# A change to a kernel

A Trainium2 kernel in raw Bass. Each change is traced through the code before it is run; then its result is given, and at the end why.

## The inputs

From the reference program:

~~~python
D_MODEL = 1024
BATCH = 1
SEQ = 512
DEPTH = 1
CHUNK = 64
Q_BLOCK = 128
ROPE_THETA = 10000.0
EPS = 1e-6
GN_EPS = 1e-5
NEG_BIG = -1e30
A_HEADS = 8
A_HEAD_DIM = 64
IDX_HEADS = 8
IDX_DIM = 64
TOPK_MAX = 256
A_WIDTH = A_HEADS * A_HEAD_DIM
R_HEADS = 4
R_QK_DIM = 128
R_V_DIM = 256
R_WIDTH = R_HEADS * R_V_DIM
D_FF = 2816
PLE_DIM = 256
IN_SPLITS = (
    A_HEADS * A_HEAD_DIM,
    A_HEAD_DIM,
    A_HEAD_DIM,
    IDX_HEADS * IDX_DIM,
    IDX_DIM,
    IDX_HEADS,
    R_HEADS * R_QK_DIM,
    R_HEADS * R_QK_DIM,
    R_HEADS * R_V_DIM,
    R_HEADS * R_V_DIM,
    D_MODEL,
    D_MODEL,
)
IN_WIDTH = sum(IN_SPLITS)
N_MIXERS = 4
NORM_EPS = 1e-6
GLA_HEADS = 4
GLA_DK = D_MODEL // 2
GLA_DV = D_MODEL
GLA_RANK = 16
GLA_TAU = 16.0
GLA_CHUNK = 64
GLA_IN = 2 * GLA_DK + 2 * GLA_DV + GLA_RANK
RWKV_HEAD = 64
RWKV_HEADS = D_MODEL // RWKV_HEAD
RWKV_DECAY_RANK = 64
RWKV_A_RANK = 64
RWKV_GATE_RANK = 128
RWKV_GN_EPS = 64e-5
RWKV_SHIFT_MIXES = 6
SB_HEADS = 16
def setup_inputs(seed=0):
    out = dict(first_inputs(seed))
    for name, value in second_inputs(seed + 1).items():
        if name != "x":
            out[name + "_2"] = value
    return out
def setup_inputs(seed=0):
    import zlib
    import numpy as np
    out = dict(_drawn_inputs(seed))
    spreads = {}
    factors = {'ffn1_norm': 3.48,
     'ret_gn': 4.979,
     'ffn2_norm': 3.613,
     'ple_norm': 31.231,
     'l0_gla_out_norm_2': 5.097,
     'l0_norm2_2': 4.155,
     'l0_ffn_conv_b_2': 4.284,
     'final_norm_2': 8.376}
    for name, (base, spread) in spreads.items():
        noise = np.random.default_rng([zlib.crc32(name.encode()), seed]).standard_normal(out[name].shape)
        drawn = base * np.exp(spread * noise) if base else spread * noise
        out[name] = jnp.asarray(drawn.astype(out[name].dtype))
    for name, factor in factors.items():
        out[name] = (out[name] * factor).astype(out[name].dtype)
    return out
~~~

## The kernel

This version passes the check below. Parts that the changes do not touch are left out, as marked.

~~~python
from contextlib import ExitStack
import numpy as np
import concourse.bass as bass
from concourse import mybir
F32 = mybir.dt.float32
F32R = mybir.dt.float32r
I32 = mybir.dt.int32
ALU = mybir.AluOpType
ACT = mybir.ActivationFunctionType
AX_X = mybir.AxisListType.X
P = 128
S = 512
NT = S // P
D = 1024
KD = D // P
FF = 2816
KF = FF // P
CHUNK = 64
TOPK = min(256, S // 4)
TOPK_STEPS = 8
A_HEADS, A_DIM = 8, 64
AVW = A_DIM + A_HEADS
RVA = 256 + AVW
GVA = 256 + 16
R_HEADS, R_QK, R_V = 4, 128, 256
G_HEADS, G_DK, G_DV, G_RANK, G_TAU = 4, 128, 256, 16, 16.0
PLE = 256
NORM_EPS, GN_EPS = 1e-6, 1e-5
NEG_BIG = -1e30
# ... lines 30 to 35 stand in the diff
SLAB = 8 * P
DOWN_SLABS = 3
DOWN_LAST = (KF - 2 * 8) * P
TWO_PI = 2.0 * np.pi
PI_A = 6.28125
PI_B = float(np.float32(np.floor((TWO_PI - PI_A) * 2 ** 21) / 2 ** 21))
PI_C = float(np.float32(TWO_PI - PI_A - PI_B))
PI_MAX = 3.1415925
VECTORS = [("ffn1_norm", KD), ("mix_norm", KD), ("ret_gn", KD), ("ffn2_norm", KD), ("ple_norm", KD),
           ("final_norm", KD), ("l0_norm1", KD), ("gla_out_norm", KD), ("l0_norm2", KD), ("final_norm_2", KD),
           ("b_alpha", 4), ("conv_w0", 2 * KF), ("conv_w1", 2 * KF), ("conv_w2", 2 * KF), ("conv_b", 2 * KF)]
COL = {name: sum(n for _, n in VECTORS[:i]) for i, (name, _) in enumerate(VECTORS)}
NCOLS = sum(n for _, n in VECTORS)
C_ID, C_MASK, C_INV_A, C_INV_R, C_SGN_A, C_SGN_R, NCONST = 0, P, P + CHUNK, P + CHUNK + 1, P + CHUNK + 2, P + CHUNK + 3, P + CHUNK + 4
MIX = [("rg", 0, 0), ("kk",), ("iq", 0), ("rot", "kk"), ("iq", 1), ("rot", "iq", 0), ("iq", 2), ("rot", "iq", 1), ("iq", 3),
       ("rot", "iq", 2), ("rot", "iq", 3), ("rq", 0), ("rk", 0), ("rot", "rq", 0), ("rg", 0, 1), ("rot", "rk", 0), ("rva", 0),
       ("index", 3, 0), ("index", 3, 1), ("index", 3, 2), ("index", 3, 3), ("topk", 3, 0), ("rq", 1), ("rscore", 0, 0),
       ("rscore", 0, 1), ("rscore", 0, 2), ("rscore", 0, 3), ("topk", 3, 1), ("index", 2, 0), ("ry", 0), ("rk", 1), ("rsq", 0),
       ("topk", 3, 2), ("rg", 1, 0), ("rsum", 0), ("rot", "rq", 1), ("rfin", 0), ("rot", "rk", 1), ("rg", 1, 1), ("topk", 3, 3),
       ("index", 2, 1), ("topk", 3, 4), ("rlo", 0), ("rv", 1), ("rq", 2), ("rscore", 1, 0), ("rscore", 1, 1), ("rscore", 1, 2),
       ("rscore", 1, 3), ("topk", 3, 5), ("rk", 2), ("index", 2, 2), ("ry", 1), ("rsq", 1), ("topk", 3, 6), ("rg", 2, 0),
       ("rsum", 1), ("rot", "rq", 2), ("topk", 3, 7), ("rg", 2, 1), ("rfin", 1), ("rot", "rk", 2), ("rv", 2), ("index", 2, 3),
       ("topk", 2, 0), ("rlo", 1), ("rq", 3), ("rscore", 2, 0), ("rscore", 2, 1), ("rscore", 2, 2), ("rscore", 2, 3),
       ("index", 1, 0), ("topk", 2, 1), ("rk", 3), ("ry", 2), ("rsq", 2), ("index", 1, 1), ("topk", 2, 2), ("topk", 2, 3),
       ("rg", 3, 0), ("index", 1, 2), ("rg", 3, 1), ("rsum", 2), ("rot", "rq", 3), ("topk", 2, 4), ("index", 1, 3), ("rfin", 2),
       ("rot", "rk", 3), ("topk", 2, 5), ("aq", 0), ("rv", 3), ("rot", "aq", 0), ("topk", 2, 6), ("rlo", 2), ("aq", 1),
       ("rscore", 3, 0), ("rscore", 3, 1), ("rscore", 3, 2), ("rscore", 3, 3), ("topk", 2, 7), ("aq", 2), ("ry", 3), ("rsq", 3),
       ("rot", "aq", 1), ("topk", 1, 0), ("aq", 3), ("rsum", 3), ("rot", "aq", 2), ("rfin", 3), ("gb", 0), ("gate", "gb", 0),
       ("rot", "aq", 3), ("rlo", 3), ("gate", "ga", 0), ("topk", 1, 1), ("ga", 0), ("logits", 3, 0), ("logits", 3, 1),
       ("logits", 3, 2), ("logits", 3, 3), ("topk", 1, 2), ("topk", 1, 3), ("topk", 1, 4), ("wb", 0), ("logits", 0, 0),
       ("logits", 0, 1), ("logits", 0, 2), ("logits", 0, 3), ("topk", 1, 5), ("probs", 3), ("gb", 1), ("turn", 3, 0),
       ("turn", 3, 1), ("pv", 3, 0), ("turn", 3, 2), ("pv", 3, 1), ("turn", 3, 3), ("pv", 3, 2), ("attend", 3),
       ("gate", "gb", 1), ("wb", 1), ("logits", 2, 0), ("logits", 2, 1), ("logits", 2, 2), ("logits", 2, 3), ("topk", 1, 6),
       ("topk", 1, 7), ("probs", 0), ("gb", 2), ("turn", 0, 0), ("attend", 0), ("gate", "gb", 2), ("probs", 2), ("wb", 2),
       ("turn", 2, 0), ("turn", 2, 1), ("pv", 2, 0), ("turn", 2, 2), ("pv", 2, 1), ("attend", 2), ("logits", 1, 0),
       ("logits", 1, 1), ("logits", 1, 2), ("logits", 1, 3), ("probs", 1), ("gb", 3), ("turn", 1, 0), ("turn", 1, 1),
       ("pv", 1, 0), ("attend", 1), ("gate", "gb", 3), ("wb", 3), ("wa", 0), ("gwa", 0), ("mg", 0), ("ga", 1),
       ("gate", "ga", 1), ("gwa", 1), ("mg", 1), ("ga", 2), ("gate", "ga", 2), ("wa", 2), ("gwa", 2), ("mg", 2), ("ga", 3),
       ("gate", "ga", 3), ("gwa", 3), ("mg", 3), ("gb", 4), ("gate", "gb", 4), ("wb", 4), ("ga", 4), ("gate", "ga", 4),
       ("wa", 4), ("gwa", 4), ("mg", 4), ("gb", 5), ("gate", "gb", 5), ("wb", 5), ("ga", 5), ("gate", "ga", 5), ("gwa", 5),
       ("mg", 5), ("gb", 6), ("gate", "gb", 6), ("wb", 6), ("ga", 6), ("gate", "ga", 6), ("wa", 6), ("gwa", 6), ("mg", 6),
       ("gb", 7), ("gate", "gb", 7), ("wb", 7), ("ga", 7), ("gate", "ga", 7), ("gwa", 7), ("mg", 7), ("wout", 0), ("wout", 1),
       ("wout", 2), ("wout", 3), ("wout", 4), ("wout", 5), ("wout", 6), ("wout", 7)]
PLE_STEPS = [("pgate", 0), ("pgate", 1), ("pproj", 0), ("pproj", 1)] + [("pgate", m) for m in range(2, KD)]
GLA = [("gva", 0), ("gk", 0), ("alpha",), ("gq", 0), ("cum", 0), ("gpre", 0), ("cum", 1), ("cum", 2), ("gv", 1), ("cum", 3), ("gsc", 0),
       ("res", 0), ("gk", 1), ("gkv", 0), ("gq", 1), ("gout", 0), ("gpre", 1), ("gv", 2), ("gsc", 1), ("res", 1),
       ("gk", 2), ("gkv", 1), ("gq", 2), ("gout", 1), ("gn", 0), ("gpre", 2), ("gv", 3), ("gsc", 2), ("res", 2),
       ("gk", 3), ("gkv", 2), ("gq", 3), ("gout", 2), ("gn", 1), ("gpre", 3), ("gr", 0), ("gr", 1), ("gt", 0),
       ("gsc", 3), ("gt", 1), ("gr", 2), ("gkv", 3), ("gr", 3), ("gout", 3), ("gn", 2), ("gt", 2), ("gt", 3),
       ("gr", 4), ("res", 3), ("gr", 5), ("gn", 3), ("gt", 4), ("gt", 5), ("gr", 6), ("gt", 6), ("gr", 7),
       ("gt", 7)]
GLA += [("gwout", m) for m in range(KD)]
PROJECTS = {"rva": (3, 4), "rv": (2, 2), "rg": (1, 1), "kk": (1, 1), "iq": (1, 1), "rq": (1, 1), "rk": (1, 1),
            "aq": (1, 1), "attend": (0, 1), "wa": (1, 2), "ga": (1, 1), "gb": (1, 1), "wb": (1, 1), "wout": (1, 1),
            "pgate": (1, 1), "pproj": (1, 4), "gva": (3, 4), "alpha": (0, 4), "gk": (1, 1), "gq": (1, 1),
            "gv": (2, 2), "gr": (1, 1), "gout": (0, 2), "gwout": (1, 1)}
GATES = ("rg", "ga", "gb", "pgate", "gr")
ROPE = ("kk", "iq", "aq", "rq", "rk")
class Plan:
    def __init__(self):
        self.slabs = self.tiles = self.mids = 0
        self.release = []
        self.width = []
        self.first = {}
    def up(self, name):
        self.first[name] = (self.slabs, self.tiles)
        for _ in range(2 * KF):
            self.tiles += 1
            self.release.append(("tile", self.tiles))
            self.width.append(SLAB)
        self.slabs += 2 * KF
    def down(self, name):
        self.first[name] = (self.slabs, self.tiles)
        for _ in range(KD):
            self.tiles += 1
            for s in range(DOWN_SLABS - 1):
                self.mids += 1
                self.release.append(("mid", self.mids))
                self.width.append(SLAB)
            self.release.append(("tile", self.tiles))
# ... lines 116 to 118 left out
        self.first[name] = (self.slabs, self.tiles)
# ... lines 120 to 127 left out
def layer_program(nc, A, out):
    plan = Plan()
# ... lines 130 to 137 left out
    plan.down("down3")
    N = plan.slabs
    with ExitStack() as ctx:
        def sb(name, shape, dt=F32, on=ctx):
            return on.enter_context(nc.sbuf_tensor(name, shape, dt))
        def sem(name):
            return ctx.enter_context(nc.semaphore(name))
        w_raw = sb("w_raw", [P, RING, SLAB])
        w_hi = sb("w_hi", [P, RING, SLAB], F32R)
        w_lo = sb("w_lo", [P, RING, SLAB], F32R)
        h = sb("h", [P, KD, S])
        u_hi = sb("u_hi", [P, KD, S], F32R)
# ... lines 150 to 154 left out
        ones = sb("ones", [P, P])
# ... lines 156 to 222 left out
        acc = ctx.enter_context(nc.psum_tensor("acc", [P, BANKS, S], F32))
        aux = ctx.enter_context(nc.psum_tensor("aux", [P, 4, S], F32))
# ... lines 225 to 237 left out
        tile_done = sem("tile_done")
# ... lines 239 to 241 left out
        sq_ready = sem("sq_ready")
        sq_added = sem("sq_added")
# ... lines 244 to 357 left out
        def blk(b):
            return slice(b * P, (b + 1) * P)
# ... lines 360 to 363 left out
        def _(sp):
# ... lines 365 to 404 left out
            sp.wait_ge(tile_done, plan.first["mix"][1])
# ... lines 406 to 429 left out
            sp.wait_ge(tile_done, plan.first["ple"][1])
# ... lines 431 to 439 left out
            load_down("down3", A["w_down3"])
# ... lines 441 to 454 left out
        def _(pool):
            pool.memset(ones[:, :], 1.0).then_inc(consts_set, 1)
            pool.memset(eps[:, 0:1], NORM_EPS).then_inc(consts_set, 1)
            pool.memset(eps[:, 1:2], GN_EPS).then_inc(consts_set, 1)
            def lo_part(slot, width, count):
                pool.wait_ge(hi_ready, count)
                for at in range(0, width, SLAB // 2):
                    part = slice(at, min(at + SLAB // 2, width))
                    ins = pool.tensor_tensor(w_lo[:, slot, part], w_raw[:, slot, part], w_hi[:, slot, part].bitcast(F32), ALU.subtract)
# ... lines 464 to 519 left out
            lo_run(at("gla") + 3, at("down3"))
            lo_down(at("down3"))
# ... lines 522 to 526 left out
        def _(act):
# ... lines 528 to 533 left out
            def split_slabs(upto):
                while done[0] < min(upto, N):
                    n = done[0]
                    used = None
                    if n >= RING:
                        kind, count = plan.release[n - RING]
                        used = (tile_done if kind == "tile" else slab_used, count)
                    hi_part(n % RING, plan.width[n], load_count(n), used)
                    done[0] += 1
            def norm_chunk(k, c, gain, tile=None):
                if tile is not None:
                    act.wait_ge(tile_freed, tile + 1)
                if gain is not None:
                    act.activation(u_hi[:, c, :], h[:, c, :], ACT.Copy, scale=gain).then_inc(u_hi_ready, 1)
# ... lines 548 to 557 left out
            def ffn_up(f, name):
# ... lines 559 to 567 left out
                with act.Fori(0, rounds - 1) as i:
                    for b in range(2):
                        def ahead(j):
                            n = n0 + RING + j
                            hi_part(n % RING, SLAB, i * 16 + load_count(n), (tile_done, i * 4 + (t0 + j + 1)))
# ... lines 573 to 577 left out
            def conv_up(f, name):
# ... lines 579 to 601 left out
                with act.Fori(0, rounds) as i:
                    for p in (1, 2):
                        def ahead(j):
                            n = n0 + RING + j
                            hi_part(n % RING, SLAB, i * 16 + load_count(n), (tile_done, i * 4 + (t0 + j + 1)))
# ... lines 607 to 615 left out
            def ffn_down(name, k, gain):
                n0, t0 = plan.first[name]
                for m in range(KD):
                    if m < KD - 1:
                        split_slabs(n0 + DOWN_SLABS * (m + 1) + RING)
                    if name == "down3" and m == KD - 1:
# ... lines 622 to 651 left out
            for c in range(KD):
                act.wait_ge(x_loaded[c], 16)
                act.activation(u_hi[:, c, :], h[:, c, :], ACT.Copy, scale=col("ffn1_norm", c)).then_inc(u_hi_ready, 1)
# ... lines 655 to 665 left out
            for step in MIX:
# ... lines 667 to 710 left out
                elif kind == "attend":
                    b = step[1]
                    act.wait_ge(tile_done, t + 1)
                    act.activation(ya_hi[:, :, blk(b)], acc[:, t % BANKS, :].rearrange("p (c q) -> p c q", c=4), ACT.Copy).then_inc(split_hi, 1)
# ... lines 715 to 727 left out
            def gla_hi(c):
# ... lines 729 to 731 left out
                act.activation(u_hi[:, c, :], h[:, c, :], ACT.Copy, scale=small[:, 48 + c:49 + c]).then_inc(u_hi_ready, 1)
# ... lines 733 to 760 left out
            for step in GLA:
# ... lines 762 to 765 left out
                if kind == "alpha":
# ... lines 767 to 772 left out
                    for c in range(G_HEADS):
                        act.wait_ge(al_ln, G_HEADS + c + 1)
                        act.activation(al_tmp[c], al_tmp[c], ACT.Ln, bias=ones[:, 0:1]).then_inc(al_ln, 1)
# ... lines 776 to 811 left out
            ffn_down("down3", 6, lambda m: None)
            for part in range(2):
                if part:
                    last_squares(1, plan.first["down3"][1] + KD - 1)
# ... lines 816 to 821 left out
        def _(dve):
# ... lines 823 to 838 left out
            def u_lo_chunk(k, c, gain):
                dve.wait_ge(u_hi_ready, KD * k + c + 1)
                dve.scalar_tensor_tensor(u_lo[:, c, :], h[:, c, :], gain, u_hi[:, c, :].bitcast(F32),
# ... lines 842 to 872 left out
            def ffn_up(f, name):
                t0 = plan.first[name][1]
                with dve.Fori(0, KF // 2) as i:
                    for b in range(2):
                        dve.wait_ge(tile_done, i * 4 + (t0 + 2 * b + 1))
                        dve.tensor_tensor(gate_t[:, b, :], acc[:, (t0 + 2 * b) % BANKS, :], rstd[:, :], ALU.mult).then_inc(tile_freed, 1)
                        dve.wait_ge(tile_done, i * 4 + (t0 + 2 * b + 2))
                        dve.tensor_tensor(up_t[:, b, :], acc[:, (t0 + 2 * b + 1) % BANKS, :], rstd[:, :], ALU.mult).then_inc(tile_freed, 1)
# ... lines 881 to 886 left out
            def conv_up(f, name):
# ... lines 888 to 892 left out
                def evict(part, i2, p):
                    c = 2 * p + part
                    dve.wait_ge(tile_done, i2 * 2 + (t0 + c + 1))
                    if p:
                        dve.wait_ge(conv_done, i2 * 2 + (c - 1))
                    dve.tensor_tensor((z_gate, z_up)[part][:, 2:2 + S], acc[:, (t0 + c) % BANKS, :], rstd[:, :], ALU.mult).then_inc(tile_freed, 1)
# ... lines 899 to 945 left out
            def last_chunk(part):
                t = plan.first["down3"][1] + KD - 1 + part
                tok = slice(part * HALF, (part + 1) * HALF)
                dve.wait_ge(tile_done, t + 1)
                dve.scalar_tensor_tensor(h[:, KD - 1, tok], acc[:, t % BANKS, 0:HALF], 1.0, h[:, KD - 1, tok],
# ... lines 951 to 963 left out
            def scaled(c, part):
                tok = slice(part * HALF, (part + 1) * HALF)
                spread_out = acc[:, (plan.first["down3"][1] + KD + 1 + part) % BANKS, 0:HALF]
# ... lines 967 to 970 left out
            def ffn_down(name, k, gain, half):
                t0 = plan.first[name][1]
                for m in range(KD):
                    if name == "down3" and m == KD - 1:
                        break
                    dve.wait_ge(tile_done, t0 + m + 1)
                    dve.scalar_tensor_tensor(h[:, m, :], acc[:, (t0 + m) % BANKS, :], half, h[:, m, :],
# ... lines 978 to 997 left out
            for step in MIX:
                kind = step[0]
                n, t = plan.first[step]
                bank = acc[:, t % BANKS, :]
                if kind in PROJECTS:
                    dve.wait_ge(tile_done, t + 1)
                if kind == "rva":
                    for tt in range(NT):
                        bank = acc[:, (t + tt) % BANKS, :]
                        dve.wait_ge(tile_done, t + tt + 1)
# ... lines 1008 to 1016 left out
                elif kind == "rv":
                    v = rv[:, step[1] % 2, :, :]
                    for i in range(2):
                        dve.wait_ge(tile_done, t + i + 1)
                        part = v[:, 2 * i:2 * i + 2, :]
                        dve.tensor_tensor(part, acc[:, (t + i) % BANKS, :].rearrange("p (a b) -> p a b", a=2),
# ... lines 1023 to 1054 left out
                elif kind == "topk":
# ... lines 1056 to 1061 left out
                    for _ in range(TOPK // 8 // TOPK_STEPS):
# ... lines 1063 to 1121 left out
                elif kind == "attend":
                    b = step[1]
                    dve.wait_ge(split_hi, nth(split_steps, (step, 0)) + 1)
                    dve.tensor_tensor(ya_lo[:, :, blk(b)], bank.rearrange("p (c q) -> p c q", c=4), ya_hi[:, :, blk(b)].bitcast(F32),
                                      ALU.subtract).then_inc(tile_freed, 1)
                elif kind == "wa":
                    if step[1]:
                        dve.wait_ge(split_ready, nth(lo_steps, (("mg", step[1] - 1), 0)) + 1)
                    for i in range(2):
                        dve.wait_ge(tile_done, t + i + 1)
                        dve.tensor_copy(gate_t[:, i, :], acc[:, (t + i) % BANKS, :]).then_inc(tile_freed, 1)
# ... lines 1133 to 1171 left out
            def gla_lo(c):
                dve.wait_ge(u_hi_ready, KD * 4 + c + 1)
                dve.scalar_tensor_tensor(u_lo[:, c, :], h[:, c, :], small[:, 48 + c:49 + c], u_hi[:, c, :].bitcast(F32),
# ... lines 1175 to 1185 left out
            for step in PLE_STEPS:
                n, t = plan.first[step]
                if step[0] == "pgate":
# ... lines 1189 to 1192 left out
                    dve.wait_ge(tile_done, t + 1)
                    dve.tensor_tensor(gate_t[:, m % 2, :], acc[:, t % BANKS, :], rstd[:, :], ALU.mult).then_inc(tile_freed, 1)
# ... lines 1195 to 1200 left out
                else:
                    for i in range(4):
                        dve.wait_ge(tile_done, t + i + 1)
                        dve.tensor_copy(proj[:, 4 * step[1] + i, :], acc[:, (t + i) % BANKS, :]).then_inc(tile_freed, 1)
# ... lines 1205 to 1223 left out
            for step in GLA:
                kind = step[0]
                n, t = plan.first[step]
                bank = acc[:, t % BANKS, :]
                if kind in PROJECTS:
                    dve.wait_ge(tile_done, t + 1)
                if kind == "gva":
                    for tt in range(NT):
                        bank = acc[:, (t + tt) % BANKS, :]
# ... lines 1233 to 1235 left out
                        dve.wait_ge(tile_done, t + tt + 1)
# ... lines 1237 to 1242 left out
                elif kind == "alpha":
                    for c in range(G_HEADS):
                        dve.wait_ge(tile_done, t + c + 1)
                        dve.tensor_scalar(gcum[:, c, :], acc[:, (t + c) % BANKS, :], col("b_alpha", c), None, ALU.add).then_inc(tile_freed, 1)
# ... lines 1247 to 1261 left out
                elif kind == "gv":
                    for i in range(2):
                        dve.wait_ge(tile_done, t + i + 1)
                        dve.tensor_tensor(gvt[:, step[1] % 2, 2 * i:2 * i + 2, :], acc[:, (t + i) % BANKS, :].rearrange("p (a b) -> p a b", a=2),
# ... lines 1266 to 1298 left out
                elif kind == "gout":
                    r = step[1]
                    for i in range(2):
                        dve.wait_ge(tile_done, t + i + 1)
                        dve.tensor_copy(go[:, r, 2 * i:2 * i + 2, :], acc[:, (t + i) % BANKS, :].rearrange("p (a b) -> p a b", a=2)).then_inc(tile_freed, 1)
# ... lines 1304 to 1328 left out
            ffn_down("down3", 6, lambda m: None, 1.0)
# ... lines 1330 to 1343 left out
        def _(pe):
# ... lines 1345 to 1348 left out
            def slabs_ready(n):
                pe.wait_ge(lo_ready, n + 1)
            def free_bank(t):
                if t >= BANKS:
                    pe.wait_ge(tile_freed, t - BANKS + 1)
                return acc[:, t % BANKS, :]
            def mm3(o, w, x_hi, x_lo, first, last):
                slot, columns = w
                pe.matmul(o, w_lo[:, slot, columns], x_hi, start=first, stop=False)
                pe.matmul(o, w_hi[:, slot, columns], x_lo, start=False, stop=False)
                return pe.matmul(o, w_hi[:, slot, columns], x_hi, start=False, stop=last)
            def sums(k):
                pe.wait_ge(sq_added, SQ[k + 1])
                claim(0)
                if k in SPREAD:
                    for i, total in enumerate((ssum, ssum2) if k == 4 else (ssum,)):
                        for tt in range(NT):
                            last = pe.matmul(aux[:, 0, i * NT + tt:i * NT + tt + 1], total[:, blk(tt)], ones[:, 0:1], start=True, stop=True)
                else:
                    last = pe.matmul(aux[:, 0, :], ones[:, :], ssum[:, :], start=True, stop=True)
                last.then_inc(stat_done, 1)
                for bank in range(3):
                    free_when[bank] = (rstd_ready, k + 1)
            def spread(k):
                pe.wait_ge(diag_ready, SPREAD.index(k) + 1)
                for i in range(2 if k == 4 else 1):
                    last = pe.matmul(aux[:, 1 + i, :], ones[:, :], sq[:, i, :], start=True, stop=True)
                last.then_inc(rstd_spread, 1)
            def fm_tile(t, blocks, x_hi, x_lo, ready=None, between=None, used=None, at=6):
                o = free_bank(t)
                seen = None
                for k, (n, b) in enumerate(blocks):
                    if n != seen:
                        slabs_ready(n)
                        seen = n
                    if ready is not None:
                        pe.wait_ge(*ready(k))
                    if between is not None and k == at:
                        between()
                    last = mm3(o, (n % RING, blk(b)), x_hi[:, k, :], x_lo[:, k, :], k == 0, k == len(blocks) - 1)
                    if used is not None and k < KD - 1:
                        last.then_inc(used, 1)
                last.then_inc(tile_done, 1)
            def final_sums(part):
                pe.wait_ge(sq_ready, SQ[7] + part)
                for tt in (2 * part, 2 * part + 1):
                    last = pe.matmul(aux[:, tt, 0:1], sq[:, 1, blk(tt)], ones[:, 0:1], start=False, stop=True)
                last.then_inc(stat_done, 1)
            def final_spread(part):
                tok = slice(part * HALF, (part + 1) * HALF)
                pe.wait_ge(out_diag, part + 1)
                o = acc[:, (plan.first["down3"][1] + KD + 1 + part) % BANKS, 0:HALF]
                pe.matmul(o, ones[:, :], diag[:, tok], start=True, stop=True).then_inc(out_spread, 1)
                if part:
                    pe.matmul(aux[:, 1, HALF:S], ones[:, :], diag[:, tok], start=True, stop=True).then_inc(out_spread, 1)
            def last_down(f, name):
                n0, t0 = plan.first[name]
                for m in range(KD - 1):
                    o = free_bank(t0 + m)
                    for k in range(KF):
                        n = n0 + DOWN_SLABS * m + k // 8
                        slabs_ready(n)
                        if m == 0 and (k == 0 or k >= KF - 4):
                            pe.wait_ge(hid_ready, HIDDEN[f] - KF + max(k + 1, KF - 4))
                        last = mm3(o, (n % RING, blk(k % 8)), hid_hi[:, k, :], hid_lo[:, k, :], k == 0, k == KF - 1)
                        if k % 8 == 7:
                            last.then_inc(slab_used, 1)
                    last.then_inc(tile_done, 1)
                for part in range(2):
                    tok = slice(part * HALF, (part + 1) * HALF)
                    o = free_bank(t0 + KD - 1 + part)[:, 0:HALF]
                    for k in range(KF):
                        n = n0 + DOWN_SLABS * (KD - 1) + k // 8
                        slabs_ready(n)
                        if part == 0 and k == 14:
                            pe.wait_ge(sq_added, SQ[7] - 1)
                            for tt in range(NT):
                                pe.matmul(aux[:, tt, 0:1], ssum[:, blk(tt)], ones[:, 0:1], start=True, stop=False)
                        if part == 1 and k == 4:
                            final_sums(0)
                        if part == 1 and k == 14:
                            final_spread(0)
# ... lines 1431 to 1436 stand in the diff
                    if tt % per_tile == 0:
                        free_bank(t + tt // per_tile)
                    if between is not None and tt in between:
                        between[tt]()
                    o = acc[:, (t + tt // per_tile) % BANKS, (tt % per_tile) * width:(tt % per_tile + 1) * width]
                    for k in range(KD):
                        slot = (n + k // per_slab) % RING
                        columns = slice((k % per_slab) * width, (k % per_slab + 1) * width)
                        slabs_ready(n + k // per_slab)
                        pe.matmul(o, u_lo[:, k, blk(tt)], w_hi[:, slot, columns], start=k == 0, stop=False)
                        pe.matmul(o, u_hi[:, k, blk(tt)], w_lo[:, slot, columns], start=False, stop=False)
                        last = pe.matmul(o, u_hi[:, k, blk(tt)], w_hi[:, slot, columns], start=False, stop=k == KD - 1)
# ... lines 1449 to 1464 stand in the diff
                    pe.matmul(acc[:, 1, :], w_hi[:, 1, blk(c)], u_lo[:, c, :], start=False, stop=False)
                slabs_ready(1)
                for c in range(KD):
                    last = pe.matmul(acc[:, 1, :], w_lo[:, 1, blk(c)], u_hi[:, c, :], start=False, stop=c == KD - 1)
                last.then_inc(tile_done, 1)
            def ffn_up(k, name):
                n0, t0 = plan.first[name]
                if k == 0:
                    first_tiles()
                for j in range(2 if k == 0 else 0, RING):
                    fm_tile(t0 + j, [(n0 + j, b) for b in range(KD)], u_hi, u_lo, (lambda c: (u_ready, KD * k + c + 1)) if j == 0 else None,
                            {2: lambda: sums(0), 3: lambda: spread(0)}.get(j) if k == 0 else None, None, {2: 5, 3: 2}.get(j))
                    if k and j == 0:
                        sums(k)
                with pe.Fori(1, 2 * KF // RING) as i:
                    for j in range(RING):
                        pe.wait_ge(lo_ready, i * RING + (n0 + j + 1))
                        pe.wait_ge(tile_freed, i * RING + (t0 + j - BANKS + 1))
                        for b in range(KD):
                            last = mm3(acc[:, (t0 + j) % BANKS, :], ((n0 + j) % RING, blk(b)), u_hi[:, b, :], u_lo[:, b, :], b == 0, b == KD - 1)
                        last.then_inc(tile_done, 1)
            def ffn_down(f, name):
                n0, t0 = plan.first[name]
                with pe.Fori(0, 2) as i:
                    for m in range(4):
                        o = acc[:, (t0 + m) % BANKS, :]
                        pe.wait_ge(tile_freed, i * 4 + (t0 + m - BANKS + 1))
                        for k in range(KF):
                            j = DOWN_SLABS * m + k // 8
                            if k % 8 == 0:
                                pe.wait_ge(lo_ready, i * (4 * DOWN_SLABS) + (n0 + j + 1))
                            if k == 0 or k >= KF - 4:
                                pe.wait_ge(hid_ready, HIDDEN[f] - KF + max(k + 1, KF - 4))
                            last = mm3(o, ((n0 + j) % RING, blk(k % 8)), hid_hi[:, k, :], hid_lo[:, k, :], k == 0, k == KF - 1)
                            if k % 8 == 7:
                                last.then_inc(slab_used, 1)
# ... lines 1501 to 1506 stand in the diff
            def mix_tile(step, upto):
                kind = step[0]
                n, t = plan.first[step]
                first, made[step] = made.get(step, 0), upto
                if kind == "rv":
                    token_tiles(t, n, R_V, 2, 4, None, (first // 2, upto // 2))
                    return
                if kind == "rva":
                    for c in range(first, upto):
                        slot, columns = (n + c // 3) % RING, slice(c % 3 * RVA, (c % 3 + 1) * RVA)
                        slabs_ready(n + c // 3)
                        for tt in range(NT):
                            if c == 0:
                                free_bank(t + tt)
                            o = acc[:, (t + tt) % BANKS, 0:RVA]
                            pe.matmul(o, u_lo[:, c, blk(tt)], w_hi[:, slot, columns], start=c == 0, stop=False)
                            pe.matmul(o, u_hi[:, c, blk(tt)], w_lo[:, slot, columns], start=False, stop=False)
                            last = pe.matmul(o, u_hi[:, c, blk(tt)], w_hi[:, slot, columns], start=False, stop=c == KD - 1)
                            if c == KD - 1:
                                last.then_inc(tile_done, 1)
                    return
                if kind == "wa":
                    for i in range(first // 4, upto // 4):
                        fm_tile(t + i, [(n, 4 * i + b) for b in range(4)], ya_hi, ya_lo)
                    return
                x_hi, x_lo = {"wb": (yr_hi, yr_lo), "wout": (mg_hi, mg_lo)}.get(kind, (u_hi, u_lo))
                o = free_bank(t)
                slabs_ready(n)
                for c in range(first, upto):
                    if step == ("kk",) and c == 6:
                        spread(1)
                    if step == ("wout", 0):
                        pe.wait_ge(split_ready, nth(lo_steps, (("mg", c), 0)) + 1)
                    last = mm3(o, (n % RING, blk(c)), x_hi[:, c, :], x_lo[:, c, :], c == 0, c == KD - 1)
                if upto == KD:
                    last.then_inc(tile_done, 1)
            for step in MIX:
                kind = step[0]
                n, t = plan.first[step]
                if step == MIX[0]:
                    fm_tile(t, [(n, b) for b in range(KD)], u_hi, u_lo, lambda c: (u_ready, KD + c + 1))
                    sums(1)
                elif kind == "to":
                    if step[2] == "wb":
                        pe.wait_ge(yr_ready, KD)
                    if step[2] == "wa":
                        pe.wait_ge(tile_freed, plan.first[attend_steps[-1]][1] + 1)
                    mix_tile(step[2:], step[1])
                elif kind in ("rva", "rv", "rg", "kk", "iq", "rq", "rk", "aq", "ga", "gb", "wout"):
                    mix_tile(step, KD)
                elif kind == "index":
                    b = step[1]
                    nk = (b + 1) * P
                    pe.wait_ge(rope_ready, nth(rope_steps, ("iq", 3)) + 1)
                    pe.wait_ge(keys_copied, 64)
                    for hd in range(2 * step[2], 2 * step[2] + 2):
                        j = index_units[b] + hd
                        rows = slice(64 * (hd % 2), 64 * (hd % 2) + 64)
                        claim(2 + j % 2)
                        pe.matmul(aux[:, 2 + j % 2, 0:nk], q8[rows, hd // 2, blk(b)], ikd[rows, 0:nk], start=True, stop=True).then_inc(idx_scored, 1)
                        free_when[2 + j % 2] = (idx_relu, j + 1)
                elif kind == "rscore":
                    r, jt = step[1:]
                    nq = S - jt * P
                    pe.wait_ge(rope_ready, nth(rope_steps, ("rk", r)) + 1)
                    claim(2 + jt % 2)
                    pe.matmul(aux[:, 2 + jt % 2, 0:nq], rqk[:, 1, blk(jt)], rqk[:, 0, jt * P:S], start=True, stop=True).then_inc(rs_done, 1)
                    free_when[2 + jt % 2] = (rw_ready, NT * r + jt + 1)
                elif kind == "ry":
                    r = step[1]
                    pe.wait_ge(rv_ready, 2 * r + 2)
                    claim(0)
                    claim(1)
                    for jt in range(NT):
                        pe.wait_ge(rw_ready, NT * r + jt + 1)
                        nq = S - jt * P
                        for half in range(2):
                            last = pe.matmul(aux[:, half, jt * P:S], rv[:, r % 2, jt, blk(half)], wts[:, wts_at[jt]:wts_at[jt] + nq],
                                             start=jt == 0, stop=jt == NT - 1)
                    last.then_inc(ry_done, 1)
                    free_when[0] = (ry_freed, 2 * r + 1)
                    free_when[1] = (ry_freed, 2 * r + 2)
                elif kind == "rsum":
# ... lines 1590 to 1592 left out
                    for tt in range(NT):
                        last = pe.matmul(aux[:, 0, tt:tt + 1], ssum[:, blk(tt)], ones[:, 0:1], start=True, stop=True)
                    last.then_inc(stat_done, 1)
                    free_when[0] = (ret_diag, r + 1)
                elif kind == "rfin":
# ... lines 1598 to 1600 left out
                    pe.matmul(aux[:, 1, :], ones[:, :], ssum[:, :], start=True, stop=True).then_inc(ret_spread, 1)
                    free_when[1] = (split_in, nth(made_steps, (("rlo", r), 1)) + 1)
                elif kind == "logits":
# ... lines 1604 to 1609 left out
                    for hd in (2 * u, 2 * u + 1):
                        j = A_HEADS * i + hd
                        rows = slice(64 * (hd % 2), 64 * (hd % 2) + 64)
                        pe.matmul(aux[:, 2 + j % 2, 0:nk], q8[rows, hd // 2, blk(b)], akd[rows, 0:nk], start=True, stop=True).then_inc(lg_done, 1)
                        free_when[2 + j % 2] = (lg_read, j + 1)
                elif kind == "turn":
# ... lines 1616 to 1619 left out
                    for parity in range(2):
                        claim(parity)
                        for i in range(4):
                            last = pe.transpose(aux[:, parity, blk(i)], probs_of(b, 2 * i + parity)[:, blk(kt)], ident)
                        last.then_inc(pt_done, 1)
                        free_when[parity] = (pt_ready, g + parity + 1)
                elif kind in ("pv", "attend"):
# ... lines 1627 to 1630 left out
                    o = free_bank(t) if kt == 0 else acc[:, t % BANKS, :]
# ... lines 1632 to 1634 left out
                    if kind == "attend":
                        last.then_inc(tile_done, 1)
# ... lines 1637 to 1644 left out
            for step in PLE_STEPS:
                n, t = plan.first[step]
                if step[0] == "pgate":
                    fm_tile(t, [(n, b) for b in range(KD)], u_hi, u_lo, (lambda c: (u_ready, KD * 3 + c + 1)) if step[1] == 0 else None,
# ... lines 1649 to 1655 left out
            def turn_alow():
                pe.wait_ge(tile_freed, plan.first[("gva", 0)][1] + NT)
                for tt in range(NT):
                    last = pe.transpose(aux[0:G_RANK, 3, blk(tt)], alow_k[:, tt, :], ident)
# ... lines 1660 to 1662 left out
            for step in GLA:
                kind = step[0]
                n, t = plan.first[step]
                if kind == "gva":
                    turns = [(k, tt) for k in range(2) for tt in range(NT - 1)] + [(k, NT - 1) for k in range(2)]
                    for k, tt in turns + [(k, tt) for k in range(2, KD) for tt in range(NT)]:
# ... lines 1669 to 1671 left out
                        if tt == 0:
                            slabs_ready(n + k // 3)
# ... lines 1674 to 1676 left out
                        o = acc[:, (t + tt) % BANKS, 0:GVA]
                        pe.matmul(o, u_lo[:, k, blk(tt)], w_hi[:, slot, columns], start=k == 0, stop=False)
                        pe.matmul(o, u_hi[:, k, blk(tt)], w_lo[:, slot, columns], start=False, stop=False)
                        last = pe.matmul(o, u_hi[:, k, blk(tt)], w_hi[:, slot, columns], start=False, stop=k == KD - 1)
                        if k == KD - 1:
                            last.then_inc(tile_done, 1)
                elif kind == "alpha":
                    pe.wait_ge(alow_ready, 1)
                    pe.wait_ge(ple_loaded, 32)
                    for c in range(G_HEADS):
                        free_bank(t + c)
                        pe.matmul(acc[:, (t + c) % BANKS, :], walpha[0:G_RANK, blk(c)], alow_t[0:G_RANK, :], start=True, stop=True).then_inc(tile_done, 1)
                elif kind == "gv":
                    token_tiles(t, n, G_DV, 2, 4)
                elif kind in ("gk", "gq", "gr"):
                    fm_tile(t, [(n, b) for b in range(KD)], u_hi, u_lo, None, turn_alow if step == ("gk", 0) else None)
                elif kind == "gsc":
# ... lines 1694 to 1696 left out
                    for tt in range(NT):
                        last = pe.transpose(aux[:, 3, blk(tt)], up_t[:, 1, blk(tt)], ident)
# ... lines 1699 to 1718 left out
                elif kind == "gout":
                    r = step[1]
                    pe.wait_ge(gsc_ready, r + 1)
                    for tt in range(NT):
                        if tt % 2 == 0:
                            free_bank(t + tt // 2)
                        o = acc[:, (t + tt // 2) % BANKS, (tt % 2) * G_DV:(tt % 2 + 1) * G_DV]
# ... lines 1726 to 1732 left out
                        if tt % 2:
                            last.then_inc(tile_done, 1)
                elif kind == "gt":
# ... lines 1736 to 1738 left out
                    for tt in range(NT):
                        last = pe.transpose(aux[:, 2 + c % 2, blk(tt)], go[:, c // 2, tt, blk(c % 2)], ident)
# ... lines 1741 to 1746 left out
            last_down(2, "down3")
# ... lines 1748 to 1772 left out
def kernel(**inputs):
# ... lines 1774 to 1820 left out
    arrays = {
# ... lines 1822 to 1824 left out
        "vectors": np.concatenate([columns(vectors[name]) for name, _ in VECTORS], 1),
# ... lines 1826 to 1850 left out
~~~

## The check

Each version is built for the chip and then run in the instruction-level simulator with its race detector on. The run must end, and the outputs must be finite and agree with the reference within bounds. A version can fail by a data race, a semaphore race, a deadlock, NaN or inf, wrong values, a read of memory that it has not written, or a refusal by the build. The simulator fills memory that was never written with NaN and refuses most reads of bytes that still belong to an earlier tile.

## Change 1, to the kernel above

~~~diff
--- before.py
+++ after.py
@@ -30,6 +30,7 @@
 SCORE_MAX = 3.0e38
 TAKEN = -3.0e38
 RING = 4
+WARM = 12
 BANKS = 4
 POOL_OUT = (0, 1)
 HALF = S // 2
@@ -1431,6 +1432,8 @@
                         last = mm3(o, (n % RING, blk(k % 8)), hid_hi[:, k, tok], hid_lo[:, k, tok], k == 0, k == KF - 1)
                     last.then_inc(tile_done, 1)
                 final_sums(1)
+                for _ in range(WARM):
+                    pe.matmul(acc[:, (plan.first["down3"][1] + KD - 1) % BANKS, 0:P], ones[:, :], ones[:, :], start=True, stop=True)
                 final_spread(1)
             def token_tiles(t, n, width, per_tile, per_slab, between=None, part=None):
                 for tt in range(*(part or (0, NT))):
@@ -1449,16 +1452,20 @@
                     if (tt + 1) % per_tile == 0:
                         last.then_inc(tile_done, 1)
             def first_tiles():
+                def low_w(c):
+                    return pe.matmul(acc[:, 0, :], w_lo[:, 0, blk(c)], u_hi[:, c, :], start=False, stop=c == KD - 1)
                 pe.wait_ge(hi_ready, 1)
                 for c in range(KD):
                     pe.wait_ge(u_hi_ready, c + 1)
                     pe.matmul(acc[:, 0, :], w_hi[:, 0, blk(c)], u_hi[:, c, :], start=c == 0, stop=False)
                     pe.wait_ge(u_ready, c + 1)
                     pe.matmul(acc[:, 0, :], w_hi[:, 0, blk(c)], u_lo[:, c, :], start=False, stop=False)
-                slabs_ready(0)
-                for c in range(KD):
-                    last = pe.matmul(acc[:, 0, :], w_lo[:, 0, blk(c)], u_hi[:, c, :], start=False, stop=c == KD - 1)
-                last.then_inc(tile_done, 1)
+                    if c == 2:
+                        slabs_ready(0)
+                    if c >= 2:
+                        low_w(c - 2)
+                low_w(KD - 2)
+                low_w(KD - 1).then_inc(tile_done, 1)
                 pe.wait_ge(hi_ready, 2)
                 for c in range(KD):
                     pe.matmul(acc[:, 1, :], w_hi[:, 1, blk(c)], u_hi[:, c, :], start=c == 0, stop=False)
@@ -1501,6 +1508,8 @@
                         last.then_inc(tile_done, 1)
             HIDDEN = [KF, 2 * KF, 3 * KF + 2]
             pe.wait_ge(consts_set, 3)
+            for _ in range(WARM):
+                pe.matmul(acc[:, 3, 0:P], ones[:, :], ones[:, :], start=True, stop=True)
             ffn_up(0, "up1")
             ffn_down(0, "down1")
             made = {}
~~~

### Trace

1. Hunks, in order.
 - Constants: `WARM = 12`, a Python integer used as a trip count.
 - `last_down`: twelve matmuls of `ones` by `ones` into `acc[:, (t0 + KD - 1) % BANKS, 0:P]`, between `final_sums(1)` and `final_spread(1)`; no semaphore.
 - `first_tiles`: six of the eight `w_lo` matmuls of tile 0 move into the `c` loop, two chunks behind, with `slabs_ready(0)` at `c == 2`, and the last two follow the loop; bank 0 of `acc`, `lo_ready`, `tile_done`.
 - Before `ffn_up(0, "up1")`: twelve `ones` matmuls into `acc[:, 3, 0:P]`, after `pe.wait_ge(consts_set, 3)`; no semaphore.

2. Opening warm matmuls, source. `ones` is `[P, P]` F32, written by `pool.memset(ones[:, :], 1.0).then_inc(consts_set, 1)`. The two eps memsets also add 1 each, and the PE waits for 3. All three increments must have arrived, so the memset of `ones` has completed. The read is of written bytes.

3. Legality. Stationary and moving operands are both `[128, 128]` F32 in SBUF. The output is 128 fp32 columns (512 bytes), inside one 2 KiB bank. The kernel already multiplies F32 `ones` as the stationary operand in `sums` (`ones[:, :], ssum[:, :]`) and as the moving operand in `ones[:, 0:1]`. TensorE has two SBUF read ports, one for weights and one for the moving operand, so one tensor in both roles needs nothing new. Bank index 3 is within `BANKS = 4`.

4. Does anything else touch bank 3 that early? `first_tiles` uses the literal banks 0 and 1, then `fm_tile(t0 + j, ...)` runs for j = 2 and 3. With t0 = 0, as those literals imply, tile 3 is the first user of bank 3. Its first matmul has `k == 0`, hence `start=True`, which clears the bits of the whole bank and overwrites. The warm values in columns 0 to 127 are therefore replaced. The DVE reads that bank only after `tile_done` reaches 4, behind tile 3's last matmul on the same PE queue, and the Trainium skill's tensor-engine page states that matmuls start and complete in program order. The `sums(0)` and `spread(0)` insertions write `aux`, a separate PSUM tensor. This place closes at `k == 0` in `fm_tile`.

5. `first_tiles`, trips by hand, with KD = 8.
 - c = 0: hi×hi chunk 0 with `start=True`, then hi×lo chunk 0.
 - c = 1: the same two, `start=False`.
 - c = 2: two matmuls, then `lo_ready >= 1`, then `low_w(0)`.
 - c = 5: two matmuls, `low_w(3)`.
 - c = 7: two matmuls, `low_w(5)`.
 - After the loop: `low_w(6)`, then `low_w(7)` with the increment.
 Chunks 0 to 7 each appear once. The `stop=c == KD - 1` inside `low_w` uses its own parameter, so it is true only at 7, the final matmul of the group. The only `start=True` is the first. The sum has the same 24 terms; only fp32 addition order differs.

6. Are operands ready for each `low_w(c - 2)`? `u_hi` chunk c−2 was waited for by `pe.wait_ge(u_hi_ready, c - 1)` two trips earlier. For 6 and 7 the waits of the last two trips cover it. `w_lo[:, 0, ...]` is covered by `slabs_ready(0)`, i.e. `lo_ready >= 1`, before `low_w(0)`; the rest follow on the same queue. The `w_lo` wait was moved, not dropped.

7. Can the earlier `lo_ready` wait form a cycle? Formerly the PE waited `u_hi_ready`/`u_ready` up to 8 and then `lo_ready >= 1`; now it waits `lo_ready >= 1` before `u_hi_ready >= 4`. A cycle would need the Pool's slab 0 or the ACT/DVE chunks to need something from the PE in that interval. The PE increments no semaphore between the first wait and `tile_done` at the end, in either version. With counts that only rise, every producer makes the same progress, and all waits must be met before the same `tile_done`. Moving one among them cannot block. Closed.

8. `tile_done` for tile 0 still gets exactly one increment, on the last matmul of the group. Tile 1's lines follow unchanged, including `slabs_ready(1)`. The reader of bank 0 waits `tile_done >= 1`, so it sees the whole sum.

9. Closing warm matmuls, which bank? Let t0 be the first tile of "down3". In `last_down` part 0 uses tile t0+7 and part 1 tile t0+8. The spreads go to `(t0 + KD + 1 + part) % BANKS`, so t0+9 and t0+10. These are four consecutive tiles, hence four distinct banks, and the warm bank is part 0's. Neither the open spread of part 0, nor part 1's tile, nor the coming spread shares it. `first_mm` clears only that bank.

10. Is the DVE still reading part 0's bank? Its reader is `last_chunk(0)`: `dve.scalar_tensor_tensor(h[:, KD - 1, tok], acc[:, t % BANKS, 0:HALF], ...)` with t = t0+7. No `tile_freed` wait by the PE names that tile: `free_bank(t0 + 8)` asks only for t0+5. The question is whether other waits order it. At part 1, k = 4, `final_sums(0)` waits `sq_ready >= SQ[7]`, and then sums `sq[:, 1, blk(0)]` and `blk(1)`. Those squares are the missing last chunk's: the `aux` sums opened at k = 14 of part 0 cover only `ssum` at `SQ[7] - 1`. They are made from `h[:, 7, tok]` as rewritten by `last_chunk(0)`, so they can be ready only after that instruction, which includes its PSUM read, has completed. The bodies of `last_squares` and the tail of `last_chunk` are left out, so the exact semaphore between DVE and ACT is not printed. The data dependence requires that link, and `final_sums(1)` adds a further wait at `SQ[7] + 1`. The warm writes are issued after both.

11. Does any later reader want the bank's contents? `scaled` reads `spread_out` at t0+9+part, and the second copy of spread 1 is `aux[:, 1, HALF:S]`. `last_chunk(1)` reads t0+8. No printed line reads t0+7's bank after `last_chunk(0)`. The ACT and DVE tail lines that are left out cannot be checked.

12. Bank collisions at the end: while the warm matmuls run, the DVE or ACT may read `aux` statistics or t0+9's spread. All are other banks, and the Trainium skill's PSUM page puts a collision at the same bank and quadrant. `final_spread(1)` follows in PE order, its `out_diag` wait unchanged. The warm matmuls wait on nothing, so they add no cycle.

13. Weighing. Every semaphore count is preserved, every new operand is written, and each bank written by a dummy is either overwritten with `start=True` or already consumed. The riskiest access is the closing write to part 0's bank, closed by `pe.wait_ge(sq_ready, SQ[7] + part)` through the squares of `h`. The remaining doubt is the unprinted ACT/DVE link and any unprinted user of that bank. The reordered sum moves results only by fp32 rounding. The forecast is a pass.

Verdict before the run: it passes the check (chance of passing: 94 in 100).

### Result

The version passed the check.

## Why change 1 passed

A near version failed with a data race:

~~~text
PsumBankConflict: PSUM bank conflict (core 0): DVE WRITE(aux) and the earlier PE WRITE(aux) both use PSUM bank 7, partitions 0-31, and nothing orders them: the earlier instruction is PE instruction #12 and engine DVE is only synchronized with PE instructions through #0.
Prior Instruction I-5313 :  PE Matmult out=[dt.float32@aux_set+1536:[[2048, 128], [1, 128]]] in=[dt.float32@ones_set:[[128, 128], [1, 128]], dt.float32@ones_set:[[128, 128], [1, 128]]] start_tensor_calc=True stop_tensor_calc=True tile_size=(128, 128) tile_position=(0, 0) 
[cut]
~~~

From that version to this one:

~~~diff
--- before.py
+++ after.py
@@ -1434,5 +1434,5 @@
                 final_sums(1)
                 for _ in range(WARM):
-                    pe.matmul(aux[:, 3, P:2 * P], ones[:, :], ones[:, :], start=True, stop=True)
+                    pe.matmul(acc[:, (plan.first["down3"][1] + KD - 1) % BANKS, 0:P], ones[:, :], ones[:, :], start=True, stop=True)
                 final_spread(1)
             def token_tiles(t, n, width, per_tile, per_slab, between=None, part=None):
@@ -1510,5 +1510,5 @@
             pe.wait_ge(consts_set, 3)
             for _ in range(WARM):
-                pe.matmul(aux[:, 3, 0:P], ones[:, :], ones[:, :], start=True, stop=True)
+                pe.matmul(acc[:, 3, 0:P], ones[:, :], ones[:, :], start=True, stop=True)
             ffn_up(0, "up1")
             ffn_down(0, "down1")
~~~

The place where this could most easily have broken is the bank the dummy matmuls write, since they increment no semaphore. The near version's message shows it. Its PE matmul writes `aux` at offset 1536 with `ones` as both operands. The partition step 2048 is the row of `aux` in elements (4 × 512), so the offset counts elements too, and 3 × 512 = 1536 is column 0 of `aux[:, 3, ...]`. That is the opening loop's `aux[:, 3, 0:P]`. A DVE write to `aux` in the same bank had no wait on any PE instruction after #0, so nothing ordered the two.

In this version the opening loop writes `acc[:, 3, 0:P]`. Bank 3 is next written by the PE itself, in `fm_tile` for `j = 3`, whose `k == 0` matmul has `start=True`. The DVE reads it in `ffn_up` only after `dve.wait_ge(tile_done, i * 4 + (t0 + 2 * b + 2))`, an increment later in PE program order. The PSUM page states that matmuls start and complete in program order and that engines must be guarded by bank and quadrant; that rule decides the case.

The closing loop's bank was last read by `last_chunk(0)`; `pe.wait_ge(sq_ready, SQ[7] + part)` likely orders it, through lines left out.

On a chip. No chip run of this version is shown, and a pass in the simulator leaves that open.

The trace in hindsight. The forecast was right. Steps 4 and 10 decided it: tile 3's `start=True` and `tile_done` for the opening loop, the `sq_ready` chain for the closing one. Step 10 rests on left-out lines: the link from `last_chunk(0)` to `sq_ready` is inferred from the data, and step 11 on unprinted tail lines. The pass settles both as far as the checker sees. Step 4 took t0 = 0 from the literal banks; the pass agrees with that.

To carry over. When unsignalled filler matmuls are added, choose a bank that holds no open accumulation group and no data still to be read, whose next other-engine access already waits on a later matmul of the same PE queue, and whose last reader or writer on another engine the PE has already waited for.
